# A change to a kernel

A Trainium2 kernel in Tile. Each change is traced through the code before it is run; then its result is given, and at the end why.

## The inputs

From the reference program:

~~~python
D_MODEL = 1024
BATCH = 1
SEQ = 256
DEPTH = 2
CTX_LEN = 256
GRID_W = 64
HEAD_DIM = 64
MIX_W = D_MODEL
A_HEADS = D_MODEL // (4 * HEAD_DIM)
A_DK = HEAD_DIM // 2
A_DV = HEAD_DIM
A_W = A_HEADS * HEAD_DIM
B_HEADS = 3 * D_MODEL // (8 * HEAD_DIM)
B_KV_HEADS = 2
B_W = B_HEADS * HEAD_DIM
B_KV_W = B_KV_HEADS * HEAD_DIM
C_HEADS = 3 * D_MODEL // (8 * HEAD_DIM)
C_W = C_HEADS * HEAD_DIM
WIN_H = 8
WIN_W = 16
Q_BLOCK = 128
ROPE_THETA = 10000.0
EPS = 1e-6
SPLIT_SIZES = (A_W, A_W, A_W, A_W, B_W, B_KV_W, B_KV_W, B_W, C_W, C_W, C_W, C_W)
IN_W = sum(SPLIT_SIZES)
N_MIXERS = 2
RMS_EPS = 1e-6
LN_EPS = 1e-5
GMLP_EXPAND = 2
GMLP_WIDTH = GMLP_EXPAND * D_MODEL
GMLP_CHUNK = 128
GMLP_GROUPS = 8
GMLP_GROUP_WIDTH = GMLP_WIDTH // GMLP_GROUPS
HEADS_PER_GROUP = D_MODEL // HEAD_DIM
DILATED_GROUPS = ((128, 1), (512, 4), (2048, 16))
N_DIL_GROUPS = len(DILATED_GROUPS)
ATTN_WIDTH = HEADS_PER_GROUP * HEAD_DIM
ATTN_BLOCK = 128
N_A_LAYERS = (DEPTH + 1) // 2
def setup_inputs(seed=0):
    out = dict(first_inputs(seed))
    for name, value in second_inputs(seed + 1).items():
        if name != "x":
            out[name + "_2"] = value
    return out
def setup_inputs(seed=0):
    import zlib
    import numpy as np
    out = dict(_drawn_inputs(seed))
    spreads = {}
    factors = {'norm_g': 4.282,
     'b_ada': 4.317,
     'diff_q_norm': 8.0,
     'diff_k_norm': 8.0,
     'lambda_q1': 5.256,
     'lambda_k1': 7.892,
     'lambda_q2': 8.0,
     'lambda_k2': 8.0,
     'diff_subln': 6.096,
     'gqa_q_norm': 8.0,
     'gqa_k_norm': 8.0,
     'nat_q_norm': 8.0,
     'nat_k_norm': 8.0,
     'nat_rpb': 8.0,
     'a_ln_b_2': 30.265,
     'norm_post_2': 4.885,
     'a_ln_g_2': 8.0,
     'a_b_s_2': 4.253}
    for name, (base, spread) in spreads.items():
        noise = np.random.default_rng([zlib.crc32(name.encode()), seed]).standard_normal(out[name].shape)
        drawn = base * np.exp(spread * noise) if base else spread * noise
        out[name] = jnp.asarray(drawn.astype(out[name].dtype))
    for name, factor in factors.items():
        out[name] = (out[name] * factor).astype(out[name].dtype)
    return out
~~~

## The kernel

This version passes the check below. Parts that the changes do not touch are left out, as marked.

~~~python
import math
from contextlib import ExitStack
import numpy as np
import concourse.bass as bass
import concourse.tile as tile
from concourse import mybir
from concourse.masks import make_identity
from concourse._compat import with_exitstack
F32 = mybir.dt.float32
F32R = mybir.dt.float32r
F16 = mybir.dt.float16
BF16 = mybir.dt.bfloat16
AF = mybir.ActivationFunctionType
ALU = mybir.AluOpType
AX = mybir.AxisListType
PSUM = bass.MemoryType.PSUM
P = 128
D = 1024
KC = D // P
EPS = 1e-6
LN_EPS = 1e-5
NEG = -1.0e30
BANKS = {"pj": 3, "sc": 2, "tr": 2}
NW, NRAW, NEARLY = 8, 3, 12
PSCALE = 2.0**14
PLAIN = ("", "", "", "")
HALF = ("", "g", "", "g")
MOST = ("g", "g", "", "g")
KINDS = ("A", "A", "B", "B", "C", "C", "C")
YCOL = (0, 128, 256, 448, 640, 768, 896)
class Line:
    def __init__(self):
        self.t = 0.0
        self.tasks = []
        self.free = {}
    def add(self, gen, delay=0.0, after=()):
        task = {"gen": gen, "at": self.t + delay, "delay": delay, "after": list(after), "done": None}
        self.tasks.append(task)
        return task
    def spend(self, us):
        self.t += us
    def at(self, task):
        if any(d["done"] is None for d in task["after"]):
            return None
        return max([task["at"]] + [d["done"] + task["delay"] for d in task["after"]])
    def step(self, task):
        try:
            d = next(task["gen"])
            task["after"] = []
            task["at"] = self.t + d
        except StopIteration:
            task["done"] = self.t
            self.tasks.remove(task)
    def poll(self):
        while True:
            for task in self.tasks:
                at = self.at(task)
                if at is not None and at <= self.t:
                    break
            else:
                return
            self.step(task)
    def finish(self, tasks):
        while [x for x in tasks if x["done"] is None]:
            at, _, task = min(
                (self.at(x), i, x) for i, x in enumerate(self.tasks) if self.at(x) is not None
            )
            self.t = max(self.t, at)
            self.step(task)
    def take(self, what, n, of):
        held = self.free.setdefault(what, [0.0] * of)
        held.sort()
        if held[n - 1] > self.t:
            return False
        held[:n] = [math.inf] * n
        return True
    def take_all(self, *wants):
        if any(sorted(self.free.setdefault(w, [0.0] * of))[n - 1] > self.t for w, n, of in wants):
            return False
        return all([self.take(*w) for w in wants])
    def give(self, what, n, later=0.0):
        held = self.free[what]
        for _ in range(n):
            held[held.index(math.inf)] = self.t + later
@with_exitstack
def tile_kernel(ctx, tc, a, out):
    nc = tc.nc
    per = ctx.enter_context(tc.tile_pool(name="per", bufs=1))
    wpool = ctx.enter_context(tc.tile_pool(name="wpool", bufs=1))
    sm = ctx.enter_context(tc.tile_pool(name="sm", bufs=1))
    hpool = ctx.enter_context(tc.tile_pool(name="hpool", bufs=1))
    scr = ctx.enter_context(tc.tile_pool(name="scr", bufs=1))
    psum = ctx.enter_context(tc.tile_pool(name="psum", bufs=1, space=PSUM))
    ident = per.tile([P, P], F32, name="ident")
    make_identity(nc, ident)
    mhalf = per.tile([P, 8], F32, name="mhalf")
    nc.gpsimd.memset(mhalf, -0.5)
    xs = per.tile([P, 2, D], F32, name="xs")
    ccol = per.tile([P, KC, 2], F32, name="ccol")
    gcols = per.tile([P, 2, KC], F32, name="gcols")
# ... lines 101 to 103 left out
    def urgent(n):
        def deco(f):
            def g(*p, **k):
                with tc.high_priority(n):
                    return f(*p, **k)
            return g
        return deco
    stage = [wpool, NRAW]
    def load_raw(src, q):
        pool, n = stage
        raw = pool.tile([P, 2, 512], F32, tag="raw", bufs=n, name="raw")
        w = src.shape[2]
        nk = 1024 // w
        flat = raw.rearrange("p k c -> p (k c)").rearrange("p (k c) -> p k c", c=w)
        nc.sync.dma_start(flat, src[:, nk * q : nk * q + nk, :])
        return raw
    def load_piece(src, q, how=""):
        w = src.shape[2]
        nk = 1024 // w
        flat = lambda t: t.rearrange("p k c -> p (k c)").rearrange("p (k c) -> p k c", c=w)
        raw = load_raw(src, q)
        hi = wpool.tile([P, 2, 512], F32R, tag="whi", bufs=NW, name="whi")
        lo = wpool.tile([P, 2, 512], F32R, tag="wlo", bufs=NW, name="wlo")
        if "v" in how:
            nc.vector.tensor_copy(hi, raw)
        else:
            nc.scalar.copy(hi, raw)
        if "g" in how:
            for j in range(2):
                nc.gpsimd.tensor_tensor(lo[:, j], raw[:, j], hi[:, j].bitcast(F32), ALU.subtract)
        else:
            nc.vector.tensor_tensor(lo, raw, hi.bitcast(F32), ALU.subtract)
        return [(flat(hi)[:, k], flat(lo)[:, k]) for k in range(nk)]
    def load_w(src, how=PLAIN):
        return [c for q in range(src.shape[2] // P) for c in load_piece(src, q, how[q])]
    def mm3(ps, act, tb, w, c0, c1, k0=0, first=True, last=True, ks=range(KC)):
        ahi, alo = act
        for k in ks:
# ... lines 142 to 151 left out
    def rstd_of(ss, n, scale, eps, tag):
        ms = sm.tile([P, 8], F32, tag=tag + "m", bufs=4, name="ms")
        nc.gpsimd.tensor_scalar(ms[:, :n], ss, scale, eps, ALU.mult, ALU.add)
        rs = sm.tile([P, 8], F32, tag=tag + "r", bufs=4, name="rs")
        nc.gpsimd.tensor_tensor(rs[:, :n], ms[:, :n], mhalf[:, :n], ALU.pow)
        return rs[:, :n]
    def s512(name):
        return scr.tile([P, 512], F32, tag="s512", bufs=3, name=name)
    def bank(tag, name, shape=(P, 512)):
        return psum.tile(list(shape), F32, tag=tag, bufs=BANKS[tag], name=name)
    po_bank = psum.tile([P, 2, 2, P], F32, name="po_bank")
    po_next = [0]
    def po_slot():
        po_next[0] ^= 1
        return po_bank[:, po_next[0]]
    def x_act():
        return tuple(hpool.tile([P, KC, 256], F32R, tag=f"hx{t}", name=f"hx{t}") for t in "hl")
    def row_rstd(x, vec=False):
        ss = sm.tile([P, 2], F32, tag="hss", bufs=4, name="hss")
        for hf in range(2):
            junk = scr.tile([P, 512], BF16, tag="sq", bufs=1, name="junk")
            xh = x[:, hf * 512 : (hf + 1) * 512]
            if vec:
                nc.vector.tensor_tensor_reduce(junk, xh, xh, 1.0, 0.0, ALU.mult, ALU.add, ss[:, hf : hf + 1])
            else:
                nc.scalar.activation(junk, xh, AF.Square, accum_out=ss[:, hf : hf + 1])
        sst = sm.tile([P, 1], F32, tag="hst", bufs=4, name="hst")
        nc.vector.tensor_tensor(sst, ss[:, 0:1], ss[:, 1:2], ALU.add)
        return rstd_of(sst, 1, 1.0 / D, EPS, "h")
# ... lines 181 to 184 left out
        ps = bank("tr", "hps", (P, 4, P))
# ... lines 186 to 198 left out
    def make_h_gain(tb, act, npre):
# ... lines 200 to 202 left out
        for hf in range(2):
# ... lines 204 to 212 left out
            nc.vector.tensor_tensor(lo[:, o, t], ps, hi[:, o, t].bitcast(F32), ALU.subtract)
    def row_halves(t, src):
        nc.sync.dma_start(t, src.partition_broadcast(P))
        return [t[:, hf * 512 : (hf + 1) * 512] for hf in range(2)]
    def y_to_act(c, tb, act, scale):
        hi, lo = act
        n = len(c)
        ps = bank("tr", "yps", (P, 4, P))
        for i, (src, _) in enumerate(c):
            nc.tensor.transpose(ps[:, i, :], src, ident)
        c0 = c[0][1]
        t = slice(tb * P, (tb + 1) * P)
        nc.scalar.mul(hi[:, c0 : c0 + n, t], ps[:, :n, :], scale)
        nc.vector.scalar_tensor_tensor(
            lo[:, c0 : c0 + n, t], ps[:, :n, :], scale, hi[:, c0 : c0 + n, t].bitcast(F32), ALU.mult, ALU.subtract
        )
    def split_v(dst, src, wk, eng=nc.vector):
        w = src.shape[-1]
        of = lambda t: t.rearrange("p (n m d) -> p n m d", m=dst.shape[2], d=64)
        v1, v2, v3 = (dst[:, :, :, i, :] for i in range(3))
        nc.scalar.copy(v1, of(src))
        r1 = of(wk.tile([P, 256], F32, tag="vr", bufs=1, name="vr")[:, :w])
        eng.tensor_tensor(r1, of(src), v1, ALU.subtract)
        nc.gpsimd.tensor_copy(v2, r1)
        nc.gpsimd.tensor_tensor(v3, r1, v2, ALU.subtract)
    @urgent(400)
    def softmax_t(pss, n, nm, sign, z, wk):
        nch = n // P
        pe = wk.tile([P, n], F32, tag="pe", bufs=2, name="pe")
        zs = [z] + [small(1, "zp", 4) for _ in pss[1:]]
        c = 0
        for ps, zz in zip(pss, zs):
# ... lines 245 to 249 left out
        pp = wk.tile([P, 2, n], F16, tag="pp", bufs=2, name="pp")
        nc.scalar.mul(pp[:, 0, :], pe, PSCALE)
        nc.vector.scalar_tensor_tensor(pp[:, 1, :], pe, PSCALE, pp[:, 0, :], ALU.mult, ALU.subtract)
        pt = wk.tile([P, 2, nch, P], F16, tag="pt", bufs=3, name="pt")
# ... lines 254 to 258 left out
    def scores(units):
        for i in range(3):
            for o, q, k in units:
                nc.tensor.matmul(o, q[i == 2], k[i == 1], start=(i == 0), stop=(i == 2))
    @urgent(80)
    def pv(ps, pt, vs):
        n = len(vs)
        for i, v in enumerate(vs):
            v = v.rearrange("p t d -> p (t d)")
            nc.tensor.matmul(ps, pt[:, 0, i, :], v[:, 0:128], start=(i == 0), stop=False)
            nc.tensor.matmul(ps[:, 64:128], pt[:, 0, i, :], v[:, 128:192], start=False, stop=False)
            nc.tensor.matmul(ps, pt[:, 1, i, :], v[:, 0:128], start=False, stop=(i == n - 1))
    def small(w, tag, bufs=4):
        return sm.tile([P, w], F32, tag=tag, bufs=bufs, name=tag)
    def first_block():
        with ExitStack() as st:
            pool = lambda name, **k: st.enter_context(tc.tile_pool(name=name, **k))
# ... lines 276 to 278 left out
            x1d = dr.tile([2, P, D], F32, name="x1d")
            def act_tiles(strm):
                if strm == "x":
                    return x_act()
                return tuple(hp.tile([P, KC, 256], F32R, tag=f"h{strm}{t}", name=f"h{strm}{t}") for t in "hl")
            H = {"x": act_tiles("x"), "c": act_tiles("c")}
            yc = [hp.tile([P, D], F32, name=f"yc{tb}") for tb in range(2)]
            ytok = [xs[:, 0, :], xs[:, 1, :], yc[0], yc[1]]
            consts = {}
            bcol = tb_.tile([P, 2, 3, KC], F32, name="bcol")
            nc.sync.dma_start(bcol, a["bcol"])
            nc.gpsimd.tensor_scalar(bcol[:, :, 1, :], bcol[:, :, 1, :], 1.0, None, ALU.add)
            th = tb_.tile([P, KC, 2], F32, name="cth")
            nc.scalar.activation(th, ccol, AF.Tanh, scale=0.5)
            csil = tb_.tile([P, KC, 2], F32, name="csil")
            nc.vector.scalar_tensor_tensor(csil, th, 1.0, ccol, ALU.add, ALU.mult)
            nc.vector.tensor_scalar(csil, csil, 0.5, None, ALU.mult)
            cst = tb_.tile([P, KC, 32], F32, name="cst")
            nc.vector.memset(cst, 0.0)
            nc.vector.tensor_copy(cst[:, :, 0:2], csil)
            sel = tb_.tile([P, 2], F32, name="sel")
            nc.vector.tensor_reduce(
                sel, ident.rearrange("p (a b) -> p b a", a=4)[:, 0:2, :], AX.X, ALU.add
            )
            mcol = [tb_.tile([P, 3, 2, KC], F32, name=f"mcol{l}") for l in range(2)]
            def ada(l, s):
                ps = bank("sc" if l == 0 and s < 4 else "pj", "adaps")
                for q in range(4):
                    raw = load_raw(a["w_ada"][l, s], q)
                    for k in (2 * q, 2 * q + 1):
                        r = slice(32 * (k % 4), 32 * (k % 4) + 32)
                        nc.tensor.matmul(
                            ps[r, :], cst[:, k, :], raw[:, k % 2, :], start=(k < 4), stop=(k >= 4)
                        )
                rows = s512("rows")
                nc.scalar.copy(rows, ps)
                cps = bank("tr", "cps", (P, 4, 2))
                for j in range(4):
                    nc.tensor.matmul(cps[:, j, :], rows[:, j * P : (j + 1) * P], sel, start=True, stop=True)
                k = slice(4 * (s % 2), 4 * (s % 2) + 4)
                o = mcol[l][:, s // 2, :, k].rearrange("p i k -> p k i")
                nc.vector.tensor_tensor(
                    o, cps, bcol[:, l, s // 2, k].unsqueeze(2).to_broadcast([P, 4, 2]), ALU.add
                )
                if s // 2 == 1:
                    nc.vector.tensor_tensor(
                        o, o, gcols[:, l, k].unsqueeze(2).to_broadcast([P, 4, 2]), ALU.mult
                    )
            def h_halves(l, blks, rstds, hfs):
                for hf in hfs:
                    for blk in blks:
                        act, i = (H["x"], 0) if blk < 2 else (H["c"], 1)
                        make_h_half(
                            ytok[blk], rstds[blk], hf, slice((blk % 2) * P, (blk % 2) * P + P), act,
                            mcol[l][:, 1, i, :], mcol[l][:, 0, i, :],
                        )
            def times_tab(eng, kd, out, x, tab, full=True):
                dd = 32 if kd == "A" else 64
                wq = 192 if kd == "B" else 128
                if full and kd != "B":
                    v = lambda t: t[:, 0:256].rearrange("p (a g d) -> p a g d", a=2, d=dd)
                    eng.tensor_tensor(
                        v(out), v(x), tab.unsqueeze(2).to_broadcast([P, 2, 128 // dd, dd]), ALU.mult
                    )
                    return
                for i, c0, c1 in ((0, 0, wq), (1, wq, 256)):
                    if i == 1 or full:
                        v = lambda t: t[:, c0:c1].rearrange("p (g d) -> p g d", d=dd)
                        eng.tensor_tensor(
                            v(out), v(x), tab[:, i : i + 1].to_broadcast([P, (c1 - c0) // dd, dd]), ALU.mult
                        )
            def slab_state(l, s, kd):
                vw = 64 if kd == "B" else 128
                qk = [wk.tile([P, 4, 2, P], F32R, tag="qk" + t, bufs=2, name="qk") for t in "hl"]
                qx = None
                if kd == "B":
                    qx2 = wk.tile([P, 2, 4, P], F32R, tag="aux", bufs=1, name="qx")
                    qx = [qx2[:, i] for i in range(2)]
                vt = wk.tile([P, 4, vw // 64, 3, 64], BF16, tag="vt", bufs=2, name="vt")
                bias = None
                if kd == "C":
                    bias = wk.tile([P, 2, 2, 256], F32, tag="aux", bufs=1, name="rpb")
                    for hh in range(2):
                        for tb in range(2):
                            nc.sync.dma_start(bias[:, hh, tb, :], a["rpb"][l, 2 * (s - 4) + hh, tb])
                return qk, qx, vt, bias, {}
            def project(l, s, kd, S, blk, w, tabs, gtab, subt):
# ... lines 366 to 377 left out
                pj = wk.tile([P, 512], F32, tag="ev", bufs=4, name="ev")
# ... lines 379 to 381 left out
                sq = scr.tile([P, 256], F32, tag="sq", bufs=1, name="sq")
# ... lines 383 to 388 left out
                if full:
                    tg = wk.tile([P, 192], F32, tag="tg", bufs=1, name="tg")
                    nc.scalar.activation(tg[:, :gw], pj[:, cg : cg + gw], AF.Tanh, scale=0.5)
                    gt_ = wk.tile([P, 192], F32, tag=f"gate{blk}", bufs=2 if blk < 2 else 1, name="gate")
                    nc.vector.scalar_tensor_tensor(
                        gt_[:, :gw], tg[:, :gw], 1.0, pj[:, cg : cg + gw], ALU.add, ALU.mult
                    )
                    if kd == "A":
                        nc.gpsimd.tensor_tensor(gt_[:, :gw], gt_[:, :gw], subt, ALU.mult)
                    gates[blk] = gt_
                split_v(vt[:, blk : blk + 1], pj[:, 256:cg], wk, nc.gpsimd)
                qn = pj
                qv = pj[:, c0:256].rearrange("p (g d) -> p g d", d=d)
                nc.vector.tensor_tensor(qv, qv, rs.unsqueeze(2).to_broadcast([P, ng, d]), ALU.mult)
                fin = wk.tile([P, 320], F32, tag="fin", bufs=2, name="fin")
                if strm == "x" and kd != "C":
                    t1 = wk.tile([P, 256], F32, tag="t1", bufs=1, name="t1")
                    t2 = wk.tile([P, 256], F32, tag="t2", bufs=1, name="t2")
                    times_tab(nc.vector, kd, t1, qn, tabs["cos", kd][:, tb])
                    times_tab(nc.gpsimd, kd, t2, qn, tabs["sin", kd][:, tb])
                    hv = lambda t, i: t[:, 0:256].rearrange(
                        "p (g two h) -> p g two h", two=2, h=d // 2
                    )[:, :, i, :]
                    for i in range(2):
                        nc.vector.tensor_tensor(hv(fin, i), hv(t1, i), hv(t2, 1 - i), ALU.add)
                else:
                    times_tab(nc.vector, kd, fin, qn, gtab[kd], full)
                if kd == "B":
                    nc.gpsimd.tensor_copy(fin[:, 256:320], fin[:, 192:256])
                wins = (0, 192, 128) if kd == "B" else (0, 128)
                tp = bank("tr", "tp", (P, 4, P))
# ... lines 420 to 429 left out
            def attend(l, s, kd, S, blk, lam):
# ... lines 431 to 443 left out
                for ip, pr in enumerate(prs):
# ... lines 445 to 474 left out
                    ov = wk.tile([P, 2, 64], F32, tag="ov", bufs=2, name="ov")
# ... lines 476 to 478 left out
                    if kd == "A":
# ... lines 480 to 482 left out
                        od = wk.tile([P, 64], F32, tag="od", bufs=2, name="od")
# ... lines 484 to 486 left out
                        oq = wk.tile([P, 64], F32, tag="oq", bufs=1, name="oq")
# ... lines 488 to 502 left out
            def h_all(l, blk):
                rs = {blk: row_rstd(ytok[blk])}
                h_halves(l, (blk,), rs, (0, 1))
            def y_out(ya, blk, cs_):
                yt = ytok[blk]
                y_to_act(
                    [(yt[:, c * P : (c + 1) * P], c) for c in cs_], blk % 2,
                    ya["x" if blk < 2 else "c"], 0.5 / PSCALE,
                )
            gd = [dr.tile([2, KC, P], F32, name=f"gd{l}") for l in range(2)]
            def gates_out(l):
                ps = bank("tr", "gps")
                nc.tensor.transpose(ps[0:16, 0:P], mcol[l][:, 2, :, :].rearrange("p i k -> p (i k)"), ident)
                g = s512("grow")[0:16, 0:P]
                nc.scalar.copy(g, ps[0:16, 0:P])
                nc.sync.dma_start(gd[l].rearrange("i k p -> (i k) p"), g)
            def gates_of(l, i):
                return row_halves(
                    scr.tile([P, D], F32, tag="rowb", bufs=1, name="gtb"), gd[l][i].rearrange("k p -> (k p)")
                )
            def residual(l, blk):
                if l == 0:
                    load_x((blk,))
                else:
                    nc.sync.dma_start(ytok[blk], x1d[blk])
            def out_proj(l, blk, ya, ws, gt):
                strm, tb = ("x", blk) if blk < 2 else ("c", blk - 2)
                for n in range(2):
                    c = slice(n * 512, (n + 1) * 512)
                    ps = bank("pj", "ops")
                    mm3(ps, ya[strm], tb, ws[n], 0, 512)
                    o = ytok[blk][:, c]
                    nc.vector.tensor_tensor(ps, ps, gt[n], ALU.mult)
                    nc.vector.tensor_tensor(o, o, ps, ALU.add)
                    if l == 0 and strm == "x":
                        nc.sync.dma_start(x1d[tb, :, c], o)
            def load_x(blks):
                for blk in blks:
                    src = a["x" if blk < 2 else "ctx"]
                    nc.sync.dma_start(ytok[blk], src[(blk % 2) * P : (blk % 2) * P + P, :])
            with tc.tile_pool(name="stage", bufs=1) as early:
                stage[:] = early, NEARLY
                ada(0, 2)
                load_x((2, 3))
                ada(0, 0)
                load_x((0, 1))
                rstds = {blk: row_rstd(ytok[blk], True) for blk in (2, 3, 0, 1)}
                h_halves(0, (2, 3, 0, 1), rstds, (0,))
                w0 = [c for q in range(2) for c in load_piece(a["w_in"][0, 0], q, "g" if q else "")]
                ada(0, 3)
                stage[:] = wpool, NRAW
                ada(0, 1)
                stage[:] = early, NEARLY
                h_halves(0, (2, 3, 0, 1), rstds, (1,))
                w0 += [c for q in range(2, 4) for c in load_piece(a["w_in"][0, 0], q, "g")]
                stage[:] = wpool, NRAW
            wk = pool("wk", bufs=1)
            for nm, w in (("cosA", 32), ("sinA", 32), ("cosB", 64), ("sinB", 64)):
                t = tb_.tile([P, 2, w], F32, name=nm)
                nc.sync.dma_start(t, a[nm])
                consts[nm] = t
            for l in range(2):
                gains = tb_.tile([P, 448], F32, tag="gains", name="gains")
                nc.sync.dma_start(gains, a["gains"][l].partition_broadcast(P))
                lamv = s512("lamv")[:, 0:128].rearrange("p (a d) -> p a d", a=4)
                nc.sync.dma_start(lamv, a["lams"][l].partition_broadcast(P))
                lam_init = 0.8 - 0.6 * math.exp(-0.3 * l)
                lp = tb_.tile([P, 2, 32], F32, tag="lp", name="lp")
                nc.vector.tensor_tensor(lp, lamv[:, 0:2, :], lamv[:, 2:4, :], ALU.mult)
                ld = tb_.tile([P, 2], F32, tag="ld", name="ld")
                nc.vector.tensor_reduce(ld, lp, AX.X, ALU.add)
                le = tb_.tile([P, 2], F32, tag="le", name="le")
                nc.scalar.activation(le, ld, AF.Exp)
                lam = tb_.tile([P, 1], F32, tag="lam", name="lam")
# ... lines 577 to 585 left out
                tabs = {}
                for kd, n, dd in (("A", 2, 32), ("B", 2, 64)):
                    for cn in ("cos", "sin"):
                        t = tb_.tile([P, 2, n, dd], F32, tag=cn + kd + "t", name=cn + kd + "t")
                        for tb in range(2):
                            nc.gpsimd.tensor_tensor(
                                t[:, tb],
                                consts[cn + kd][:, tb, :].unsqueeze(1).to_broadcast([P, n, dd]),
# ... lines 594 to 598 left out
                for s in range(7):
                    kd = KINDS[s]
                    w = w0 if l == 0 and s == 0 else load_w(a["w_in"][l, s], PLAIN if l else MOST)
                    S = slab_state(l, s, kd)
                    for blk in (2, 3):
                        project(l, s, kd, S, blk, w, tabs, gtab, subt)
                    if l == 0:
                        if s == 6:
# ... lines 607 to 616 left out
                    for blk in (0, 1):
                        project(l, s, kd, S, blk, w, tabs, gtab, subt)
                    if l == 0 and s < 6:
                        ada(1, s)
                    if l == 0 and s in (3, 4):
                        ada(0, s + 1)
                    if (l, s) in ((0, 4), (1, 0)):
                        gates_out(l)
# ... lines 625 to 627 left out
                if l == 0:
# ... lines 629 to 637 left out
                    gt = gates_of(l, 1)
                    for blk in (2, 3):
                        residual(l, blk)
                        out_proj(l, blk, ya, ws, gt)
                    gtx = gates_of(l, 0)
                    H["c"] = act_tiles("c")
# ... lines 644 to 653 left out
                else:
                    for blk in (0, 1):
                        y_out(ya, blk, (4, 5, 6))
                    gtx = gates_of(l, 0)
                    npre = row_halves(yc[0], a["npre"][0])
                    ws = [load_w(a["w_out"][l, n]) for n in range(2)]
                    hx = x_act()
# ... lines 661 to 667 left out
    def post_add(tb, parts, npost, dst=None):
        ssp = small(4, "pss", 2)
        ts = []
        for i, (ps, c) in enumerate(parts):
            w = ps.shape[-1]
            junk = scr.tile([P, 512], BF16, tag="sq", bufs=1, name="junk")
# ... lines 674 to 679 left out
        for t, (_, c) in zip(ts, parts):
            nc.vector.scalar_tensor_tensor(xs[:, tb, c], t, rs, xs[:, tb, c], ALU.mult, ALU.add)
            if dst is not None:
                nc.sync.dma_start(dst[tb * P : (tb + 1) * P, c], xs[:, tb, c])
    def row(t, src):
        nc.sync.dma_start(t, src.partition_broadcast(P))
        return t
    def gmlp(hx):
        with ExitStack() as st:
            pool = lambda name, **k: st.enter_context(tc.tile_pool(name=name, **k))
            wk = pool("gwk", bufs=1)
            gp = pool("gp", bufs=1)
            lng = gp.tile([P, 2048], F32, name="lng")
            nc.sync.dma_start(lng, a["ln_g"][0].partition_broadcast(P))
            lnb = gp.tile([P, 2048], F32, name="lnb")
            nc.sync.dma_start(lnb, a["ln_b"][0].partition_broadcast(P))
            bs = gp.tile([P, 8], F32, name="bs")
            nc.sync.dma_start(bs, a["b_s"])
            ws = gp.tile([P, 8, P], F32, name="ws")
# ... lines 699 to 704 left out
            vn = [gp.tile([P, 2048], F32, name=f"vn{tb}") for tb in range(2)]
            st6 = [gp.tile([P, 4, 6], F32, name=f"st6_{tb}") for tb in range(2)]
# ... lines 707 to 716 left out
            for tb in range(2):
                mv = sm.tile([P, 2], F32, tag="mv", bufs=2, name="mv")
# ... lines 719 to 725 left out
            ya = tuple(gp.tile([P, 16, 256], F32R, name=t) for t in ("yh", "yl"))
            for g in range(8):
                w = load_w(a["a_w_in"][4 + g])
                for tb in range(2):
# ... lines 730 to 735 left out
                    gu = wk.tile([P, 256], F32, tag="gu", bufs=2, name="gu")
                    nc.scalar.activation(gu, pj[:, 0:256], AF.Gelu)
                    tz = wk.tile([P, 256], F32, tag="tz", bufs=2, name="tz")
# ... lines 739 to 741 left out
                    y = wk.tile([P, 256], F32, tag="gy", bufs=2, name="gy")
                    nc.vector.tensor_tensor(y, gu, tz, ALU.mult)
                    y_to_act([(y[:, i * P : (i + 1) * P], 2 * g + i) for i in range(2)], tb, ya, 0.5)
            npost = row(gp.tile([P, D], F32, name="npost"), a["npost"][0])
# ... lines 746 to 752 left out
            for tb in range(2):
# ... lines 754 to 757 left out
                if tb == 0:
                    h2 = x_act()
                    npre = row_halves(gp.tile([P, D], F32, name="npre"), a["npre"][1])
                make_h_gain(tb, h2, npre)
            return h2
    def dilated(hx):
        with ExitStack() as st:
            pool = lambda name, **k: st.enter_context(tc.tile_pool(name=name, **k))
            wk = pool("dwk", bufs=1)
            dp = pool("dp", bufs=1)
            mask = dp.tile([P, 1152], F32, name="mask")
            nc.sync.dma_start(mask, a["dmask"])
            rope = {}
            for nm in ("cosD", "sinD"):
                rope[nm] = dp.tile([P, 2, 64], F32, name=nm)
                nc.sync.dma_start(rope[nm], a[nm])
            ya = tuple(dp.tile([P, KC, 256], F32R, name=t) for t in ("yh", "yl"))
            def proj(w, tb, n=512):
                pj = bank("pj", "pj")[:, :n]
                mm3(pj, hx, tb, w, 0, n)
                return pj
            def rotate(pj, w, tb):
                t2 = wk.tile([P, 512], F32, tag="t2", bufs=1, name="t2")[:, :w]
                fin = wk.tile([P, 512], F32, tag="fin", bufs=2, name="fin")[:, :w]
                v3 = lambda t: t.rearrange("p (g d) -> p g d", d=64)
                hv = lambda t, j: t.rearrange("p (g two h) -> p g two h", two=2, h=32)[:, :, j, :]
                tab = lambda nm: rope[nm][:, tb, :].unsqueeze(1).to_broadcast([P, w // 64, 64])
                for j in range(2):
                    st_ = rope["sinD"][:, tb, 32 * (1 - j) : 32 * (2 - j)].unsqueeze(1).to_broadcast([P, w // 64, 32])
                    nc.vector.tensor_tensor(hv(t2, j), hv(pj[:, :w], 1 - j), st_, ALU.mult)
                nc.vector.tensor_tensor(v3(fin), v3(pj[:, :w]), tab("cosD"), ALU.mult)
                nc.vector.tensor_tensor(fin, fin, t2, ALU.add)
                return fin
            def rotate_pe(fin, n, tb, qk, g0):
                tp = bank("tr", "tp", (P, 4, P))
                for i in range(n):
                    nc.tensor.transpose(tp[:, i, :], fin[:, i * P : (i + 1) * P], ident)
                line.spend(0.11 * n)
                hi, lo = (t[:, 2 * g0 : 2 * g0 + n, tb * P : (tb + 1) * P] for t in qk)
                nc.scalar.copy(hi, tp[:, :n, :])
                nc.vector.tensor_tensor(lo, tp[:, :n, :], hi.bitcast(F32), ALU.subtract)
                yield 1.6
            def attend(pr, tb, qk, v01, v2, gate, lead):
# ... lines 801 to 825 left out
                        ps, m = tiles[hh, ic], small(1, "nm")
# ... lines 827 to 877 left out
                yq = wk.tile([P, P], F32, tag="yq", bufs=2, name="yq")
                rz = small(2, "rz", 6)
                nc.vector.reciprocal(rz, z)
                ov = wk.tile([P, 2, 64], F32, tag="ov", bufs=2, name="ov")
# ... lines 882 to 892 left out
            def pair(pr, last):
                qk = [wk.tile([P, 6, 256], F32R, tag="qk" + t, bufs=2, name="qk") for t in "hl"]
                v01 = wk.tile([P, 2, 2, 2, 3, 64], BF16, tag="v01", bufs=2, name="v01")
                v2 = wk.tile([P, 2, 2, 3, 64], BF16, tag="v2", bufs=2, name="v2")
                turned, gates = {}, {}
                def qkv(i, tb):
                    pj = proj(ws[i], tb)
                    fin = rotate(pj, 512 if i == 0 else 256, tb)
                    if i == 1:
                        split_v(v01[:, :, tb], pj[:, 256:512], wk)
                    turned[i, tb] = line.add(rotate_pe(fin, 4 - 2 * i, tb, qk, 2 * i), 5.0)
                def vz(tb):
                    pj = proj(ws[2], tb, 256)
                    split_v(v2[:, tb : tb + 1], pj[:, :P], wk)
                    tg = wk.tile([P, P], F32, tag="tg", bufs=1, name="tg")
                    nc.scalar.activation(tg, pj[:, P:], AF.Tanh, scale=0.5)
                    gates[tb] = wk.tile([P, P], F32, tag=f"gate{tb}", bufs=2, name="gate")
# ... lines 910 to 927 left out
            npost = row(dp.tile([P, D], F32, name="npost"), a["npost"][1])
# ... lines 929 to 945 left out
    with tc.manual_schedule(engines={mybir.EngineType.PE}):
        dilated(hx)
def _slabs(w, c=512):
    k, n = w.shape
    return np.ascontiguousarray(w.reshape(k // P, P, n // c, c).transpose(2, 1, 0, 3))
def _first_columns():
    r = lambda o, n: list(range(o, o + n))
    cols = []
    for i in range(2):
        for o in (0, 256, 512, 768):
            cols += r(o + 128 * i, 128)
    for i in range(2):
        cols += r(1024 + 192 * i, 192) + r(1408 + 64 * i, 64) + r(1536 + 64 * i, 64) + r(1664 + 192 * i, 192)
    for i in range(3):
        for o in (2048, 2432, 2816, 3200):
            cols += r(o + 128 * i, 128)
    return np.array(cols)
def _axial(d):
    nf = d // 4
    inv = np.float32(10000.0) ** (-np.arange(nf, dtype=np.float32) / np.float32(nf))
    t = np.arange(256)
    row = (t // 64).astype(np.float32)
    col = (t % 64).astype(np.float32)
    ang = np.concatenate([row[:, None] * inv, col[:, None] * inv], axis=-1).astype(np.float32)
    return np.cos(ang), np.sin(ang)
def _tables(cos, sin, scale=1.0):
    f = lambda m: np.ascontiguousarray(m.reshape(2, P, -1).transpose(1, 0, 2).astype(np.float32))
    return f(np.concatenate([cos, cos], -1)), f(np.concatenate([sin, -sin], -1))
def _layout(inp):
    g = lambda n: np.asarray(inp[n])
    f32 = np.float32
    A = {}
    A["x"] = np.ascontiguousarray(g("x")[0])
    A["ctx"] = np.ascontiguousarray(g("ctx")[0])
    A["ccol"] = np.ascontiguousarray(np.stack([g("c")[0], g("c_ctx")], -1).reshape(KC, P, 2).transpose(1, 0, 2))
    A["gcols"] = np.ascontiguousarray(g("norm_g").reshape(2, KC, P).transpose(2, 0, 1))
    A["npre"] = np.ascontiguousarray(g("norm_pre_2"))
    A["w_ada"] = np.stack([_slabs(w) for w in g("w_ada")])
    A["bcol"] = np.ascontiguousarray(g("b_ada").reshape(2, 3, KC, P).transpose(3, 0, 1, 2))
    cols = _first_columns()
    A["w_in"] = np.stack([_slabs(w[:, cols]) for w in g("w_in")])
    A["w_out"] = np.stack([_slabs(w) for w in g("w_out")])
    gains = []
    for l in range(2):
        dq, dk, bq, bk = (g(n)[l] for n in ("diff_q_norm", "diff_k_norm", "gqa_q_norm", "gqa_k_norm"))
        nq, nk, sl = (g(n)[l] for n in ("nat_q_norm", "nat_k_norm", "diff_subln"))
        gains.append(
            np.concatenate([dq, dk, bq, bk, nq, nk, np.tile(sl, 2)])
# ... lines 994 to 1000 left out
    dr = r[None, :] - r[:, None] + 7
# ... lines 1002 to 1022 left out
        blk = lambda i, j: list(range(3072 * i + 1024 * j + 128 * p, 3072 * i + 1024 * j + 128 * p + 128))
# ... lines 1024 to 1043 left out
def kernel(**inputs):
# ... lines 1045 to 1047 left out
    A = _layout(inputs)
    arrays, aps = {}, {}
    for name, arr in A.items():
        arr = np.ascontiguousarray(arr)
        arrays[f"in_{name}"] = arr
        aps[name] = nc.dram_tensor(f"in_{name}", arr.shape, mybir.dt.from_np(arr.dtype), kind="ExternalInput").ap()
    out = nc.dram_tensor("out_x", (256, D), F32, kind="ExternalOutput").ap()
# ... lines 1055 to 1059 left out
~~~

## The check

Each version is built for the chip and then run in the instruction-level simulator with its race detector on. The run must end, and the outputs must be finite and agree with the reference within bounds. A version can fail by a data race, a semaphore race, a deadlock, NaN or inf, wrong values, a read of memory that it has not written, or a refusal by the build. The simulator fills memory that was never written with NaN and refuses most reads of bytes that still belong to an earlier tile. Tile gives a tile its slot at its first write; tiles of one tag take their slots in the order in which the code first writes them, while other ready work may be reordered; a deadlock over slots is found when the kernel is built.

## Change 1, to the kernel above

~~~diff
--- before.py
+++ after.py
@@ -22,6 +22,7 @@
 NEG = -1.0e30
 BANKS = {"pj": 3, "sc": 2, "tr": 2}
 NW, NRAW, NEARLY = 8, 3, 12
+MODPOOL = True
 PSCALE = 2.0**14
 PLAIN = ("", "", "", "")
 HALF = ("", "g", "", "g")
@@ -226,12 +227,12 @@
         nc.vector.scalar_tensor_tensor(
             lo[:, c0 : c0 + n, t], ps[:, :n, :], scale, hi[:, c0 : c0 + n, t].bitcast(F32), ALU.mult, ALU.subtract
         )
-    def split_v(dst, src, wk, eng=nc.vector):
+    def split_v(dst, src, wk, eng=nc.vector, vrw=256):
         w = src.shape[-1]
         of = lambda t: t.rearrange("p (n m d) -> p n m d", m=dst.shape[2], d=64)
         v1, v2, v3 = (dst[:, :, :, i, :] for i in range(3))
         nc.scalar.copy(v1, of(src))
-        r1 = of(wk.tile([P, 256], F32, tag="vr", bufs=1, name="vr")[:, :w])
+        r1 = of(wk.tile([P, vrw], F32, tag="vr", bufs=1, name="vr")[:, :w])
         eng.tensor_tensor(r1, of(src), v1, ALU.subtract)
         nc.gpsimd.tensor_copy(v2, r1)
         nc.gpsimd.tensor_tensor(v3, r1, v2, ALU.subtract)
@@ -284,7 +285,6 @@
             H = {"x": act_tiles("x"), "c": act_tiles("c")}
             yc = [hp.tile([P, D], F32, name=f"yc{tb}") for tb in range(2)]
             ytok = [xs[:, 0, :], xs[:, 1, :], yc[0], yc[1]]
-            consts = {}
             bcol = tb_.tile([P, 2, 3, KC], F32, name="bcol")
             nc.sync.dma_start(bcol, a["bcol"])
             nc.gpsimd.tensor_scalar(bcol[:, :, 1, :], bcol[:, :, 1, :], 1.0, None, ALU.add)
@@ -293,18 +293,12 @@
             csil = tb_.tile([P, KC, 2], F32, name="csil")
             nc.vector.scalar_tensor_tensor(csil, th, 1.0, ccol, ALU.add, ALU.mult)
             nc.vector.tensor_scalar(csil, csil, 0.5, None, ALU.mult)
-            cst = tb_.tile([P, KC, 32], F32, name="cst")
-            nc.vector.memset(cst, 0.0)
-            nc.vector.tensor_copy(cst[:, :, 0:2], csil)
-            sel = tb_.tile([P, 2], F32, name="sel")
-            nc.vector.tensor_reduce(
-                sel, ident.rearrange("p (a b) -> p b a", a=4)[:, 0:2, :], AX.X, ALU.add
-            )
+            crow = dr.tile([2, KC, P], F32, name="crow")
             mcol = [tb_.tile([P, 3, 2, KC], F32, name=f"mcol{l}") for l in range(2)]
-            def ada(l, s):
-                ps = bank("sc" if l == 0 and s < 4 else "pj", "adaps")
+            def ada(s, cst, sel):
+                ps = bank("sc", "adaps")
                 for q in range(4):
-                    raw = load_raw(a["w_ada"][l, s], q)
+                    raw = load_raw(a["w_ada"][s], q)
                     for k in (2 * q, 2 * q + 1):
                         r = slice(32 * (k % 4), 32 * (k % 4) + 32)
                         nc.tensor.matmul(
@@ -316,14 +310,39 @@
                 for j in range(4):
                     nc.tensor.matmul(cps[:, j, :], rows[:, j * P : (j + 1) * P], sel, start=True, stop=True)
                 k = slice(4 * (s % 2), 4 * (s % 2) + 4)
-                o = mcol[l][:, s // 2, :, k].rearrange("p i k -> p k i")
+                o = mcol[0][:, s // 2, :, k].rearrange("p i k -> p k i")
                 nc.vector.tensor_tensor(
-                    o, cps, bcol[:, l, s // 2, k].unsqueeze(2).to_broadcast([P, 4, 2]), ALU.add
+                    o, cps, bcol[:, 0, s // 2, k].unsqueeze(2).to_broadcast([P, 4, 2]), ALU.add
                 )
                 if s // 2 == 1:
                     nc.vector.tensor_tensor(
-                        o, o, gcols[:, l, k].unsqueeze(2).to_broadcast([P, 4, 2]), ALU.mult
+                        o, o, gcols[:, 0, k].unsqueeze(2).to_broadcast([P, 4, 2]), ALU.mult
                     )
+            def rowb():
+                return tb_.tile([P, 2, D], F32, tag="rowb", bufs=1, name="rowb")
+            def cond(n):
+                t = rowb()
+                for i in range(n):
+                    nc.sync.dma_start(t[:, i, :], crow[i].rearrange("k p -> (k p)").partition_broadcast(P))
+                return t
+            def modulate(l, f, cb, n):
+                i, k = f // KC, f % KC
+                raw = wpool.tile([P, 2, 512], F32, tag="raw", bufs=NRAW, name="raw").rearrange("p k c -> p (k c)")
+                nc.sync.dma_start(raw, a["w_mod"][KC * (3 * l - 2) + f])
+                o = mcol[l][:, i, 0:n, k]
+                junk = scr.tile([P, D], BF16, tag="s512", bufs=3, name="junk")
+                nc.vector.tensor_tensor_reduce(junk, raw, cb[:, 0, :], 1.0, 0.0, ALU.mult, ALU.add, o[:, 0:1])
+                if n == 2:
+                    if MODPOOL:
+                        nc.gpsimd.tensor_tensor(raw, raw, cb[:, 1, :], ALU.mult)
+                        nc.scalar.activation(raw, raw, AF.Identity, accum_out=o[:, 1:2])
+                    else:
+                        nc.vector.tensor_tensor_reduce(junk, raw, cb[:, 1, :], 1.0, 0.0, ALU.mult, ALU.add, o[:, 1:2])
+                b, g = bcol[:, l, i, k : k + 1], gcols[:, l, k : k + 1]
+                if i == 1:
+                    nc.vector.tensor_scalar(o, o, b, g, ALU.add, ALU.mult)
+                else:
+                    nc.vector.tensor_scalar(o, o, b, None, ALU.add)
             def h_halves(l, blks, rstds, hfs):
                 for hf in hfs:
                     for blk in blks:
@@ -396,21 +415,20 @@
                     if kd == "A":
                         nc.gpsimd.tensor_tensor(gt_[:, :gw], gt_[:, :gw], subt, ALU.mult)
                     gates[blk] = gt_
-                split_v(vt[:, blk : blk + 1], pj[:, 256:cg], wk, nc.gpsimd)
+                split_v(vt[:, blk : blk + 1], pj[:, 256:cg], wk, nc.gpsimd, P)
                 qn = pj
                 qv = pj[:, c0:256].rearrange("p (g d) -> p g d", d=d)
                 nc.vector.tensor_tensor(qv, qv, rs.unsqueeze(2).to_broadcast([P, ng, d]), ALU.mult)
                 fin = wk.tile([P, 320], F32, tag="fin", bufs=2, name="fin")
                 if strm == "x" and kd != "C":
-                    t1 = wk.tile([P, 256], F32, tag="t1", bufs=1, name="t1")
                     t2 = wk.tile([P, 256], F32, tag="t2", bufs=1, name="t2")
-                    times_tab(nc.vector, kd, t1, qn, tabs["cos", kd][:, tb])
+                    times_tab(nc.vector, kd, fin, qn, tabs["cos", kd][:, tb])
                     times_tab(nc.gpsimd, kd, t2, qn, tabs["sin", kd][:, tb])
                     hv = lambda t, i: t[:, 0:256].rearrange(
                         "p (g two h) -> p g two h", two=2, h=d // 2
                     )[:, :, i, :]
                     for i in range(2):
-                        nc.vector.tensor_tensor(hv(fin, i), hv(t1, i), hv(t2, 1 - i), ALU.add)
+                        nc.vector.tensor_tensor(hv(fin, i), hv(fin, i), hv(t2, 1 - i), ALU.add)
                 else:
                     times_tab(nc.vector, kd, fin, qn, gtab[kd], full)
                 if kd == "B":
@@ -510,16 +528,16 @@
                     ya["x" if blk < 2 else "c"], 0.5 / PSCALE,
                 )
             gd = [dr.tile([2, KC, P], F32, name=f"gd{l}") for l in range(2)]
-            def gates_out(l):
+            def gates_out(l, n):
                 ps = bank("tr", "gps")
-                nc.tensor.transpose(ps[0:16, 0:P], mcol[l][:, 2, :, :].rearrange("p i k -> p (i k)"), ident)
-                g = s512("grow")[0:16, 0:P]
-                nc.scalar.copy(g, ps[0:16, 0:P])
-                nc.sync.dma_start(gd[l].rearrange("i k p -> (i k) p"), g)
-            def gates_of(l, i):
-                return row_halves(
-                    scr.tile([P, D], F32, tag="rowb", bufs=1, name="gtb"), gd[l][i].rearrange("k p -> (k p)")
-                )
+                m = n * KC
+                nc.tensor.transpose(ps[0:m, 0:P], mcol[l][:, 2, 0:n, :].rearrange("p i k -> p (i k)"), ident)
+                g = s512("grow")[0:m, 0:P]
+                nc.scalar.copy(g, ps[0:m, 0:P])
+                nc.sync.dma_start(gd[l][0:n].rearrange("i k p -> (i k) p"), g)
+            def gates_of(l, n):
+                t = rowb()
+                return [row_halves(t[:, i, :], gd[l][i].rearrange("k p -> (k p)")) for i in range(n)]
             def residual(l, blk):
                 if l == 0:
                     load_x((blk,))
@@ -541,26 +559,41 @@
                     src = a["x" if blk < 2 else "ctx"]
                     nc.sync.dma_start(ytok[blk], src[(blk % 2) * P : (blk % 2) * P + P, :])
             with tc.tile_pool(name="stage", bufs=1) as early:
+                cst = early.tile([P, KC, 32], F32, name="cst")
+                nc.vector.memset(cst, 0.0)
+                nc.vector.tensor_copy(cst[:, :, 0:2], csil)
+                sel = early.tile([P, 2], F32, name="sel")
+                nc.vector.tensor_reduce(
+                    sel, ident.rearrange("p (a b) -> p b a", a=4)[:, 0:2, :], AX.X, ALU.add
+                )
                 stage[:] = early, NEARLY
-                ada(0, 2)
+                ada(2, cst, sel)
                 load_x((2, 3))
-                ada(0, 0)
+                ada(0, cst, sel)
                 load_x((0, 1))
                 rstds = {blk: row_rstd(ytok[blk], True) for blk in (2, 3, 0, 1)}
                 h_halves(0, (2, 3, 0, 1), rstds, (0,))
                 w0 = [c for q in range(2) for c in load_piece(a["w_in"][0, 0], q, "g" if q else "")]
-                ada(0, 3)
+                ada(3, cst, sel)
                 stage[:] = wpool, NRAW
-                ada(0, 1)
+                ada(1, cst, sel)
                 stage[:] = early, NEARLY
                 h_halves(0, (2, 3, 0, 1), rstds, (1,))
                 w0 += [c for q in range(2, 4) for c in load_piece(a["w_in"][0, 0], q, "g")]
                 stage[:] = wpool, NRAW
+                for i in range(2):
+                    nc.sync.dma_start(crow[i].rearrange("k p -> p k"), csil[:, :, i])
             wk = pool("wk", bufs=1)
-            for nm, w in (("cosA", 32), ("sinA", 32), ("cosB", 64), ("sinB", 64)):
-                t = tb_.tile([P, 2, w], F32, name=nm)
-                nc.sync.dma_start(t, a[nm])
-                consts[nm] = t
+            mods = [(0, 2 * KC + k) for k in range(KC)] + [(1, f) for f in range(3 * KC)]
+            cb = {}
+            def mod_next(l, s):
+                if (l, s) == (0, 0) or not mods:
+                    return
+                if l == 0 and mods[0] == (1, 2 * KC):
+                    return
+                if l not in cb:
+                    cb[l] = cond(2 - l)
+                modulate(*mods.pop(0), cb[l], 2 - l)
             for l in range(2):
                 gains = tb_.tile([P, 448], F32, tag="gains", name="gains")
                 nc.sync.dma_start(gains, a["gains"][l].partition_broadcast(P))
@@ -583,7 +616,11 @@
                     for kd, c0, c1 in (("A", 0, 64), ("B", 64, 192), ("C", 192, 320))
                 }
                 subt = gains[:, 320:448]
-                tabs = {}
+                tabs, consts = {}, {}
+                cs4 = s512("cs").rearrange("p (t a d) -> p t a d", t=4, a=2)
+                for i, (nm, w) in enumerate((("cosA", 32), ("sinA", 32), ("cosB", 64), ("sinB", 64))):
+                    consts[nm] = cs4[:, i, :, :w]
+                    nc.sync.dma_start(consts[nm], a[nm])
                 for kd, n, dd in (("A", 2, 32), ("B", 2, 64)):
                     for cn in ("cos", "sin"):
                         t = tb_.tile([P, 2, n, dd], F32, tag=cn + kd + "t", name=cn + kd + "t")
@@ -602,6 +639,7 @@
                     S = slab_state(l, s, kd)
                     for blk in (2, 3):
                         project(l, s, kd, S, blk, w, tabs, gtab, subt)
+                        mod_next(l, s)
                     if l == 0:
                         if s == 6:
                             ya["c"] = act_tiles("c")
@@ -616,12 +654,9 @@
                             y_out(ya, blk, (0, 1, 2, 3))
                     for blk in (0, 1):
                         project(l, s, kd, S, blk, w, tabs, gtab, subt)
-                    if l == 0 and s < 6:
-                        ada(1, s)
-                    if l == 0 and s in (3, 4):
-                        ada(0, s + 1)
-                    if (l, s) in ((0, 4), (1, 0)):
-                        gates_out(l)
+                        mod_next(l, s)
+                    if (l, s) in ((0, 4), (1, 4)):
+                        gates_out(l, 2 - l)
                     if s < 6:
                         for blk in (0, 1):
                             attend(l, s, kd, S, blk, lam)
@@ -635,11 +670,10 @@
                     for blk in (0, 1):
                         attend(l, 6, "C", S, blk, lam)
                     ws = [load_w(a["w_out"][l, n]) for n in range(2)]
-                    gt = gates_of(l, 1)
+                    gtx, gt = gates_of(l, 2)
                     for blk in (2, 3):
                         residual(l, blk)
                         out_proj(l, blk, ya, ws, gt)
-                    gtx = gates_of(l, 0)
                     H["c"] = act_tiles("c")
                     for blk in (2, 3):
                         h_all(1, blk)
@@ -654,7 +688,7 @@
                 else:
                     for blk in (0, 1):
                         y_out(ya, blk, (4, 5, 6))
-                    gtx = gates_of(l, 0)
+                    (gtx,) = gates_of(l, 1)
                     npre = row_halves(yc[0], a["npre"][0])
                     ws = [load_w(a["w_out"][l, n]) for n in range(2)]
                     hx = x_act()
@@ -980,7 +1014,9 @@
     A["ccol"] = np.ascontiguousarray(np.stack([g("c")[0], g("c_ctx")], -1).reshape(KC, P, 2).transpose(1, 0, 2))
     A["gcols"] = np.ascontiguousarray(g("norm_g").reshape(2, KC, P).transpose(2, 0, 1))
     A["npre"] = np.ascontiguousarray(g("norm_pre_2"))
-    A["w_ada"] = np.stack([_slabs(w) for w in g("w_ada")])
+    A["w_ada"] = _slabs(g("w_ada")[0][:, : 2 * D])
+    rest = np.concatenate([g("w_ada")[0][:, 2 * D :], g("w_ada")[1]], 1)
+    A["w_mod"] = np.ascontiguousarray(rest.T.reshape(4 * KC, P, D))
     A["bcol"] = np.ascontiguousarray(g("b_ada").reshape(2, 3, KC, P).transpose(3, 0, 1, 2))
     cols = _first_columns()
     A["w_in"] = np.stack([_slabs(w[:, cols]) for w in g("w_in")])
~~~

### Trace

1. The hunks in order.
- `MODPOOL = True` is a new constant.
- `split_v` gains `vrw`, the width of tag "vr".
- `consts` leaves the outer scope.
- `cst` and `sel` move; DRAM tile `crow` [2,8,128] is new; `ada` serves layer 0 only, on tag "sc".
- New: `rowb` (tb_, [P,2,1024], bufs=1), `cond`, `modulate` (tags "raw", "s512", writes `mcol`).
- `project`: `vrw=P`; `t1` is removed and `fin` is added to in place.
- `gates_out(l, n)` and `gates_of(l, n)` take a stream count and use `rowb`.
- Stage block: `cst` and `sel` sit in `early`; two DMAs write `crow`.
- New: `mods`, `cb`, `mod_next`.
- The rope constants go into one "s512" tile per layer.
- `mod_next` follows each `project`; `gates_out` runs at (0,4) and (1,4).
- The gate rows are unpacked from one call.
- Layout: `w_ada` has 4 slabs; `w_mod` is [32,128,1024].

2. Does "vr" hold the slice? `vw` in `slab_state` is 64 or 128, and `of(src)` must match `vt[:, blk:blk+1]`, so w ≤ 128. `dilated` keeps 256 in its own pool "dwk".

3. Is all of `fin[0:256]` written before the in-place add? For x blocks `times_tab` runs with `full=True`: A covers 0:256 in one op, B covers 0:192 and 192:256. Output and first input of the add are the same view `hv(fin, i)`, so each element reads its own value.

4. Weight indices. `w_mod[KC*(3*l-2)+f]`: (0,16) gives 0, (0,23) gives 7, (1,0) gives 8, (1,23) gives 31. `rest` is 1024+3072 columns, transposed to 32 chunks of 128 rows, so row p of chunk j is output column 128j+p. That matches `bcol[:, l, i, k]`, laid out [p, l, i, k]. `ada` uses s = 0..3, inside the 4 slabs.

5. Does `cb` line up with the free axis of `raw`? `csil[p,k,i]` is silu(c_i[128k+p]). `crow[i].rearrange("k p -> p k")` receives `csil[:, :, i]`, so `crow[i]` flattened "(k p)" has index 128k+p, the input index d. `raw[p, d]` times `cb[p, i, d]` summed over d is the product wanted. Both streams of `crow` are written before the first `cond`, traced at (0,1).

6. Is the `crow` DMA legal? Both sides have a strided last dim: source step 2, destination step 128. The Trainium skill (DMA: Bandwidth & Descriptors) says such a pattern lowers to one descriptor per element and advises a contiguous last dim. Here that is 128×8 = 1024 descriptors over 16 engines, 64 each, far below 65,535. The partition comes from dim 0 on the SBUF side. The hardware rule allows the transfer. Whether the builder refuses a non-contiguous last dim, the Trainium skill does not say. The printed DRAM writes of the passing code have contiguous rows: `gates_out` transposes on TensorE to get them. This access is new in kind and stays an open risk.

7. The schedule of `mod_next`, four calls per slab. (0,0) returns. s=1 and s=2 pop (0,16)..(0,23). s=3..6 pop (1,0)..(1,15), 16 calls. Total 24, and the head is then (1,16), with no further call in layer 0. `gates_out(0,2)` at s=4 finds `mcol[0][:,2]` complete since s=2. `mcol[1][:,0:2]` is complete at the last call of s=6, before `h_all(1, blk)` in the tail of layer 0. In layer 1, s=0 and s=1 pop (1,16)..(1,23) with n=1, and `gates_out(1,1)` at s=4 reads only `[:, 2, 0:1, :]`. `mcol[1][:,2,1,:]` and `gd[1][1]` stay unwritten; `gates_of(1,1)` reads `gd[1][0]` only.

8. The single "rowb" slot. The order of first writes is `cb[0]` at (0,1), the layer-0 gates in the tail, `cb[1]` at (1,0), the layer-1 gates in the tail. `cb[0]` is last read at (0,6), before `gates_of(0,2)`. Are `gtx` readers traced after `cond(1)`? `gtx` is used in the layer-0 tail (lines 644 to 653, left out), which ends before layer 1 begins. `cond(1)` writes half 0 only and `modulate` with n=1 reads `cb[:, 0, :]` only. Each tile's readers precede the next tile's writer in program order, so no cycle forms.

9. Tag "s512", 3 slots. `junk` [P,1024] bf16 is 2048 bytes per partition, the same as [P,512] fp32. In the layer head `lamv` and `cs4` take two slots. `cs4` is [P,4,2,64]; cosA writes `[:,0,:,:32]`, and reads go through the same `consts` view, so the unwritten columns 32:64 are never read. The tables are built from it before the slab loop. `junk` has no reader and is released at once.

10. Tag "raw", 3 slots. `modulate` takes one after `load_w` of the slab has been traced; its consumers need `cb`, the DMA and, for `junk`, an "s512" slot. In `ada(1, ...)` the stage is `wpool`, with the same shape and bufs. Nothing holds a slot against earlier work.

11. Operands in `modulate`. All are in SBUF, so the bar on PSUM operands does not stop GpSimd here. VectorE reads `raw`, GpSimd overwrites it, ScalarE rewrites it in place with `accum_out`; Tile orders these by tile access. The accumulator outputs `o[:, 0:1]` and `o[:, 1:2]` are [P,1] fp32, as in `row_rstd`. The closing `tensor_scalar` reads both elements after both writes, and its two pointer scalars are fp32. (sum + b)·g with `bcol[:,:,1,:]` already raised by 1 equals the removed arithmetic. The sums run in fp32 over 1024 terms. The Trainium skill (ScalarE: Activation LUTs) lists identity as filler in every table set.

12. `gates_out(1,1)`: input [128,8], output `ps[0:8, 0:128]`, copied and sent to `gd[1][0:1]`; the shapes agree. With n=2 the slice is the full one of before, 16 rows.

13. Removed work. `ada(1,s)` and `ada(0,4..5)` leave together with their "pj" and "tr" uses; no manual wait is printed with them. `cst` and `sel` are read only inside the stage block.

14. Space per partition. Added: rowb 8192. Removed: scr rowb 4096, t1 1024, vr 512, consts 1536, cst 1024, sel about 32, which sums to about 8224. In the slab phase the net is near zero. In the stage phase `cst` and `sel` are still held and `wk` is not yet open, so growth is about 8192−4096−1536 = 2560 against a 48 KiB `early` pool. The totals cannot be formed, since pools at lines 276 to 278 are left out.

15. Weighing. Indices, write-before-read and slot orders all close on printed lines. No certain fault follows from the code. The riskiest new access is the element-wise `crow` write; by hardware rule it is closed by its count of 64 descriptors per engine, and the read in `cond` follows it through the tile `crow`. The remaining risks are a builder refusal of that strided DMA and the stage-phase space, both of kind H and neither shown by printed lines. The forecast is a pass, with moderate confidence.

Verdict before the run: it passes the check (chance of passing: 52 in 100).

### Result

The version passed the check. It also gave the right result on a Trainium2 chip.

## Why change 1 passed

A near version produced NaN or inf:

~~~text
NonfiniteError: gps_7326 has 1024 nan elements, 50%
~~~

From that version to this one:

~~~diff
--- before.py
+++ after.py
@@ -529,10 +529,11 @@
                 )
             gd = [dr.tile([2, KC, P], F32, name=f"gd{l}") for l in range(2)]
-            def gates_out(l):
+            def gates_out(l, n):
                 ps = bank("tr", "gps")
-                nc.tensor.transpose(ps[0:16, 0:P], mcol[l][:, 2, :, :].rearrange("p i k -> p (i k)"), ident)
-                g = s512("grow")[0:16, 0:P]
-                nc.scalar.copy(g, ps[0:16, 0:P])
-                nc.sync.dma_start(gd[l].rearrange("i k p -> (i k) p"), g)
+                m = n * KC
+                nc.tensor.transpose(ps[0:m, 0:P], mcol[l][:, 2, 0:n, :].rearrange("p i k -> p (i k)"), ident)
+                g = s512("grow")[0:m, 0:P]
+                nc.scalar.copy(g, ps[0:m, 0:P])
+                nc.sync.dma_start(gd[l][0:n].rearrange("i k p -> (i k) p"), g)
             def gates_of(l, n):
                 t = rowb()
@@ -656,5 +657,5 @@
                         mod_next(l, s)
                     if (l, s) in ((0, 4), (1, 4)):
-                        gates_out(l)
+                        gates_out(l, 2 - l)
                     if s < 6:
                         for blk in (0, 1):
~~~

The place most open to breakage is the layer-1 gate. In layer 1, `mod_next` calls `modulate(..., cb[l], 2 - l)` with n = 1, so `o = mcol[l][:, i, 0:n, k]` fills stream 0 only and `mcol[1][:, 2, 1, :]` is never written. The reader is narrowed to match: `gates_out(l, 2 - l)` transposes `mcol[l][:, 2, 0:n, :]` into `ps[0:m, 0:P]`, with m = 8.

The near version called `gates_out(l)`, which transposed `mcol[l][:, 2, :, :]` into `ps[0:16, 0:P]`. That is 16 × 128 = 2048 elements. The unwritten stream gives 8 × 128 = 1024 of them, the "1024 nan elements, 50%" of `gps_7326`. The message does not name the layer; the code fixes it as layer 1, since layer 0 pops its 8 gate columns with n = 2 at s = 1 and 2, before s = 4, and with n = 2 the repaired `gates_out` uses the same slices as the near version.

The same full-width lines stand in the earlier passing kernel. There `ada(1, s)` for s < 6 wrote `o` as [P, 4, 2], both streams.

The rule is the check's: unwritten memory holds NaN. The written extent comes from the code. No chip run of the near version is shown; its extra rows go to `gd[1][1]`, which `gates_of(l, 1)` does not read.

The trace in hindsight. The forecast was right. Step 7 decided it: it counted 24 pops in layer 0 and 8 in layer 1, found `mcol[1][:,2,1,:]` unwritten, and closed it with the slice `[:, 2, 0:1, :]`. Step 12 confirmed the shapes. Step 1 is false in one detail: only `gates_of` uses `rowb`, while `gates_out` takes a "tr" bank and an "s512" tile. The slip did not affect the forecast.

Step 15 ranked the strided `crow` write as the riskiest access; the near version broke at the gate read of step 7 instead. The build and the chip run settle both open doubts, the strided DMA of step 6 and the stage-phase space of step 14. Step 8 rested on left-out lines for the `gtx` readers. Step 2 inferred the width `256:cg` from `vt`, since `cg` is not printed.

To carry over. When a change makes a producer fill only part of a tile in some loop trips, as `0:n` with n = 2 − l does here, list every reader of that tile, transposes and copies included, and check that each slice is narrowed to the extent written in that trip.
